# HGRN2 heads taken in pairs, with compact half-width score levels in PSUM and standing score tiles

A Trainium2 kernel in Tile, reviewed for correctness before it was run.

## The reference

~~~python
import jax, jax.numpy as jnp
from jax import lax
import numpy as np
D_MODEL = 2048
BATCH = 1
SEQ = 256
DEPTH = 2
A_WIDTH = D_MODEL // 2
A_HEADS = 8
A_HEAD_DIM = A_WIDTH // A_HEADS
GMLP_CHUNK = 128
B_WIDTH = D_MODEL // 2
B_HEAD_DIM = 128
B_HEADS = B_WIDTH // B_HEAD_DIM
HGRN_CHUNK = 64
C_HEAD_DIM = 128
C_HEADS = D_MODEL // C_HEAD_DIM
ATTN_BLOCK = 128
FFN_HIDDEN = ((8 * D_MODEL // 3 + 255) // 256) * 256
CONV_WIDTH = 3
RMS_EPS = 1e-6
N_AB = (DEPTH + 1) // 2
N_C = DEPTH // 2
AB_IN = 2 * A_WIDTH + 4 * B_WIDTH
C_IN = 4 * D_MODEL + C_HEADS
kernel_name = "hybrid_gmlp_hgrn2_fox_convffn"
def rms_norm(x, gain):
    xf = x.astype(jnp.float32)
    y = xf * lax.rsqrt(jnp.mean(xf * xf, axis=-1, keepdims=True) + RMS_EPS)
    return (y * gain.astype(jnp.float32)).astype(x.dtype)
def hgrn2(q, f_logit, i, g, lower_bound, o_gain):
    bsz, seq, _ = q.shape
    dt = q.dtype
    f32 = jnp.float32
    shp = (bsz, seq, B_HEADS, B_HEAD_DIM)
    fl = f_logit.astype(f32).reshape(shp)
    lb = lower_bound.astype(f32).reshape(B_HEADS, B_HEAD_DIM)
    log_f = jnp.logaddexp(jnp.log(lb), jnp.log1p(-lb) + jax.nn.log_sigmoid(fl))
    k = (1.0 - lb) * jax.nn.sigmoid(-fl)
    nc = seq // HGRN_CHUNK
    def chunks(t):
        return t.reshape(bsz, nc, HGRN_CHUNK, B_HEADS, -1).transpose(1, 0, 3, 2, 4)
    qc = chunks(q.astype(f32).reshape(shp))
    kc = chunks(k)
    vc = chunks(i.astype(f32).reshape(shp))
    lfc = chunks(log_f)
    mask = jnp.tril(jnp.ones((HGRN_CHUNK, HGRN_CHUNK), dtype=bool))
    def step(state, xs):
        q_c, k_c, v_c, lf_c = xs
        G = jnp.cumsum(lf_c, axis=2)
        o_inter = jnp.einsum('bhtk,bhkv->bhtv', q_c * jnp.exp(G), state)
        diff = G[:, :, :, None, :] - G[:, :, None, :, :]
        decay = jnp.exp(jnp.where(mask[:, :, None], diff, -jnp.inf))
        scores = jnp.einsum('bhtk,bhtsk,bhsk->bhts', q_c, decay, k_c)
        o_intra = jnp.einsum('bhts,bhsv->bhtv', scores, v_c)
        G_end = G[:, :, -1:, :]
        new_state = (jnp.exp(G_end[:, :, 0, :])[..., None] * state
                     + jnp.einsum('bhsk,bhsv->bhkv', k_c * jnp.exp(G_end - G), v_c))
        return new_state, o_inter + o_intra
    s0 = jnp.zeros((bsz, B_HEADS, B_HEAD_DIM, B_HEAD_DIM), f32)
    _, o = lax.scan(step, s0, (qc, kc, vc, lfc))
    o = o.transpose(1, 0, 3, 2, 4).reshape(shp)
    o = rms_norm(o, o_gain) * jax.nn.silu(g.astype(f32).reshape(shp))
    return o.reshape(bsz, seq, B_WIDTH).astype(dt)
def mixer_ab(h, w_in, sp_w, sp_b, v_gain, lower_bound, o_gain, w_out):
    bsz, seq, _ = h.shape
    cuts = [A_WIDTH, 2 * A_WIDTH, 2 * A_WIDTH + B_WIDTH,
            2 * A_WIDTH + 2 * B_WIDTH, 2 * A_WIDTH + 3 * B_WIDTH]
    u, v, q, f, i, g = jnp.split(h @ w_in, cuts, axis=-1)
    u = jax.nn.gelu(u, approximate=False)
    v = jax.nn.gelu(v, approximate=False)
    v = rms_norm(v.reshape(bsz, seq, A_HEADS, A_HEAD_DIM), v_gain.reshape(A_HEADS, A_HEAD_DIM))
    v = v.reshape(bsz, seq // GMLP_CHUNK, GMLP_CHUNK, A_HEADS, A_HEAD_DIM)
    w_causal = sp_w * jnp.tril(jnp.ones((GMLP_CHUNK, GMLP_CHUNK), sp_w.dtype))
    mixed = jnp.einsum('hts,bcshd->bcthd', w_causal, v) + sp_b.T[:, :, None]
    y_a = u * mixed.reshape(bsz, seq, A_WIDTH)
    y_b = hgrn2(q, f, i, g, lower_bound, o_gain)
    return jnp.concatenate([y_a, y_b], axis=-1) @ w_out
def mixer_c(h, w_in, b_f, q_gain, k_gain, w_out):
    bsz, seq, _ = h.shape
    shp = (bsz, seq, C_HEADS, C_HEAD_DIM)
    q, k, v, g, f = jnp.split(h @ w_in, [D_MODEL, 2 * D_MODEL, 3 * D_MODEL, 4 * D_MODEL], axis=-1)
    q = rms_norm(q.reshape(shp), q_gain)
    k = rms_norm(k.reshape(shp), k_gain)
    v = v.reshape(shp)
    log_f = jax.nn.log_sigmoid(f.astype(jnp.float32) + b_f.astype(jnp.float32))
    c = jnp.cumsum(log_f, axis=1).transpose(0, 2, 1)
    scale = C_HEAD_DIM ** -0.5
    outs = []
    for blk in range(seq // ATTN_BLOCK):
        lo, hi = blk * ATTN_BLOCK, (blk + 1) * ATTN_BLOCK
        s = jnp.einsum('bthd,bshd->bhts', q[:, lo:hi], k[:, :hi]).astype(jnp.float32) * scale
        s = s + c[:, :, lo:hi, None] - c[:, :, None, :hi]
        causal = (lo + jnp.arange(ATTN_BLOCK))[:, None] >= jnp.arange(hi)[None, :]
        p = jax.nn.softmax(jnp.where(causal, s, -jnp.inf), axis=-1).astype(v.dtype)
        outs.append(jnp.einsum('bhts,bshd->bthd', p, v[:, :hi]))
    o = jnp.concatenate(outs, axis=1).reshape(bsz, seq, D_MODEL) * jax.nn.sigmoid(g)
    return o @ w_out
def conv_ffn(h, w_up, conv_w, conv_b, w_down):
    seq = h.shape[1]
    z = h @ w_up
    zp = jnp.pad(z, ((0, 0), (CONV_WIDTH - 1, 0), (0, 0)))
    z = sum(conv_w[j] * zp[:, j:j + seq] for j in range(CONV_WIDTH)) + conv_b
    a, b = jnp.split(z, 2, axis=-1)
    return (jax.nn.silu(a) * b) @ w_down
def setup_inputs(seed: int = 0) -> dict:
    key = jax.random.key(seed)
    ks = jax.random.split(key, 20)
    f32 = jnp.float32
    def dense(k, shape, fan_in):
        return jax.random.normal(k, shape, f32) * (fan_in ** -0.5)
    def gain(k, shape):
        return 1.0 + 0.02 * jax.random.normal(k, shape, f32)
    def small(k, shape, s=0.02):
        return s * jax.random.normal(k, shape, f32)
    return {
        "x": jax.random.normal(ks[0], (BATCH, SEQ, D_MODEL), f32),
        "mix_norm": gain(ks[1], (DEPTH, D_MODEL)),
        "ab_w_in": dense(ks[2], (N_AB, D_MODEL, AB_IN), D_MODEL),
        "ab_sp_w": dense(ks[3], (N_AB, A_HEADS, GMLP_CHUNK, GMLP_CHUNK), GMLP_CHUNK),
        "ab_sp_b": small(ks[4], (N_AB, A_HEADS, GMLP_CHUNK)),
        "ab_v_norm": gain(ks[5], (N_AB, A_WIDTH)),
        "hgrn_gamma": small(ks[6], (DEPTH + 1, B_WIDTH)),
        "hgrn_o_norm": gain(ks[7], (N_AB, B_HEAD_DIM)),
        "ab_w_out": dense(ks[8], (N_AB, A_WIDTH + B_WIDTH, D_MODEL), A_WIDTH + B_WIDTH),
        "c_w_in": dense(ks[9], (N_C, D_MODEL, C_IN), D_MODEL),
        "c_b_f": small(ks[10], (N_C, C_HEADS), 0.1),
        "c_q_norm": gain(ks[11], (N_C, C_HEAD_DIM)),
        "c_k_norm": gain(ks[12], (N_C, C_HEAD_DIM)),
        "c_w_out": dense(ks[13], (N_C, D_MODEL, D_MODEL), D_MODEL),
        "ffn_norm": gain(ks[14], (DEPTH, D_MODEL)),
        "ffn_w_up": dense(ks[15], (DEPTH, D_MODEL, 2 * FFN_HIDDEN), D_MODEL),
        "ffn_conv_w": dense(ks[16], (DEPTH, CONV_WIDTH, 2 * FFN_HIDDEN), CONV_WIDTH),
        "ffn_conv_b": small(ks[17], (DEPTH, 2 * FFN_HIDDEN)),
        "ffn_w_down": dense(ks[18], (DEPTH, FFN_HIDDEN, D_MODEL), FFN_HIDDEN),
    }
def reference(x, mix_norm, ab_w_in, ab_sp_w, ab_sp_b, ab_v_norm, hgrn_gamma, hgrn_o_norm,
              ab_w_out, c_w_in, c_b_f, c_q_norm, c_k_norm, c_w_out, ffn_norm, ffn_w_up,
              ffn_conv_w, ffn_conv_b, ffn_w_down):
    lb_table = jnp.cumsum(jax.nn.softmax(hgrn_gamma.astype(jnp.float32), axis=0), axis=0)
    for l in range(DEPTH):
        j = l // 2
        h = rms_norm(x, mix_norm[l])
        if l % 2 == 0:
            h = mixer_ab(h, ab_w_in[j], ab_sp_w[j], ab_sp_b[j], ab_v_norm[j],
                         lb_table[l], hgrn_o_norm[j], ab_w_out[j])
        else:
            h = mixer_c(h, c_w_in[j], c_b_f[j], c_q_norm[j], c_k_norm[j], c_w_out[j])
        x = x + h
        h = rms_norm(x, ffn_norm[l])
        x = x + conv_ffn(h, ffn_w_up[l], ffn_conv_w[l], ffn_conv_b[l], ffn_w_down[l])
    return x
_drawn_inputs = setup_inputs
def setup_inputs(seed=0):
    import zlib
    import numpy as np
    out = dict(_drawn_inputs(seed))
    spreads = {}
    factors = {'ab_sp_b': 5.729,
     'ab_v_norm': 7.688,
     'hgrn_gamma': 8.0,
     'hgrn_o_norm': 5.718,
     'c_b_f': 5.06,
     'c_q_norm': 8.0,
     'c_k_norm': 8.0,
     'ffn_norm': 2.862,
     'ffn_conv_b': 3.042}
    for name, (base, spread) in spreads.items():
        noise = np.random.default_rng([zlib.crc32(name.encode()), seed]).standard_normal(out[name].shape)
        drawn = base * np.exp(spread * noise) if base else spread * noise
        out[name] = __import__('jax').numpy.asarray(drawn.astype(out[name].dtype))
    for name, factor in factors.items():
        out[name] = (out[name] * factor).astype(out[name].dtype)
    return out
~~~

## The kernel before

This version passed the check below.

Parts that the change does not touch are left out, as marked.

~~~python
import math
from contextlib import ExitStack
import concourse.bass as bass
import concourse.tile as tile
from concourse import mybir
from concourse._compat import with_exitstack
F32 = mybir.dt.float32
F32R = mybir.dt.float32r
BF16 = mybir.dt.bfloat16
AF = mybir.ActivationFunctionType
ALU = mybir.AluOpType
AX = mybir.AxisListType
P = 128
S = 256
D = 2048
KT = D // P
NH = 8
CH = 16
HID = 5632
HT = HID // P
STEPS = ((3, 1), (3, 1), (3, 2), (2, 0))
BLK = 32
LAG = 6
LAST = 7
WAIT = 2
JOIN = 12
HALF = 8
EPS = 1e-6
WARM = 9
HALVED = 12
AHEAD = {2: 2, 4: 4, 6: 6}
BEHIND = {6: 8, 8: 12}
LANE = 64
LEVELS = (64, 32, 16, 8, 4, 2, 1)
NL = len(LEVELS)
MCOLS = 2 * (NL + 1) * P
C_MIX, C_FFN, C_GAM = 0, 32, 64
C_ON, C_VN, C_QN, C_KN, C_BF = 88, 89, 97, 98, 99
C_CW = 100
C_CB = C_CW + 2 * 3 * 2 * HT
NPP = C_CB + 2 * 2 * HT
K_ID, K_TRI, K_CM, K_REV = 0, 128, 256, 384
NK = K_REV + P
LNEXP = "natural_log_exp_and_others"
TABLE = {AF.Ln: LNEXP, AF.Exp: LNEXP, AF.Sigmoid: "sigmoid_and_others",
         AF.Gelu: "gelu_and_others", AF.Silu: "silu_and_others"}
@with_exitstack
def tile_trunk(ctx: ExitStack, tc: tile.TileContext, x, pp_d, cst_d, mlev_d, msk_d,
               w_v, w_f, w_g, w_i, w_q, w_u, w_abo, w_cf, w_cqkv, w_cg, w_co, w_up, w_dn, spw_d, spb_d, out):
    nc = tc.nc
    V, SC, PE = nc.vector, nc.scalar, nc.tensor
    cp = ctx.enter_context(tc.tile_pool(name="cp", bufs=1))
    wp = ctx.enter_context(tc.tile_pool(name="wp", bufs=4))
    apool = ctx.enter_context(tc.tile_pool(name="ap", bufs=KT))
    tp = ctx.enter_context(tc.tile_pool(name="tp", bufs=2))
    pm = ctx.enter_context(tc.tile_pool(name="pm", bufs=4, space=bass.MemoryType.PSUM))
# ... lines 57 to 62 left out
    for c0, n in ((0, 1), (1, 1), (2, 1), (3, 1), (4, 2), (6, 2), (8, 4), (12, 4)):
        t = cp.tile([P, n, S], F32, tag=f"x{c0}", name=f"x{c0}")
        xload.append((t, c0, n))
        xT += [t[:, i] for i in range(n)]
    fetch = {c0: (t, x[:, c0:c0 + n, :]) for t, c0, n in xload}
    pp = cp.tile([P, -(-NPP // LANE) * LANE], F32, tag="pp", name="pp")
    cst = cp.tile([P, NK], F32, tag="cst", name="cst")
    ones = cp.tile([P, P], F32, tag="ones", name="ones")
    one1 = cp.tile([P, LANE], F32, tag="one1", name="one1")[:, 0:1]
# ... lines 72 to 74 left out
    V.memset(one1, 1.0)
    ident = cst[:, K_ID:K_ID + P]
    order = mybir.DependencyInfo(mybir.DependencyClass.NoSync, mybir.DependencyReason.DATA)
    epoch = {"set": None, "load": None, "ops": []}
    def act(out_, in_, func, **kw):
        name = TABLE.get(func)
        if name is not None and name != epoch["set"]:
            ld = SC.preload_act_table_set(name)
            for o in epoch["ops"]:
                tc.add_manual_dep(ld.ins, o.ins.name, order, reason="table order")
            epoch.update(set=name, load=ld, ops=[ld])
        r = SC.activation(out_, in_, func, **kw)
        if name is not None:
            tc.add_manual_dep(r.ins, epoch["load"].ins.name, order, reason="table order")
            epoch["ops"].append(r)
        return r
    def view(ap, off, *dims):
        return bass.AP(ap.tensor, ap.offset + off, [list(ap.ap[0])] + [list(d) for d in dims])
    def turned(ap):
        return view(ap, 0, (1, 2), (2, P))
    def bank(tag="px"):
        n = nm(tag)
        return small["pool"].tile([P, 512], F32, tag=tag, name=n, bufs=small[tag])
    small = {}
    def small_banks(stack, **tags):
        small.update(pool=stack.enter_context(tc.tile_pool(name=nm("px"), bufs=1, space=bass.MemoryType.PSUM)), **tags)
    flight, queue, free, soon = [], [], [], []
    def tick():
        for e in list(soon):
            if e[0] == 0:
                soon.remove(e)
                free.append(e[1])
            else:
                e[0] -= 1
        while queue and len(flight) < depth[0]:
            flight.append(queue.pop(0))
        for some in (free, flight):
            for g in list(some):
                if next(g, some) is some:
                    some.remove(g)
    depth = [2]
    def start(g):
        if next(g, g) is not g:
            free.append(g)
    def after(n, g):
        soon.append([n, g])
    def behind(r, what):
        if what in deep:
            tc.add_manual_dep(r.ins, deep[what].ins.name, order, reason="behind what was handed over")
        return r
    def act_in(*args, **kw):
        return behind(act(*args, **kw), "act")
    def copy_in(*args, **kw):
        return behind(SC.activation(*args, **kw), "act")
    def sum_in(*args):
        return behind(V.tensor_tensor(*args), "sub")
    def mm_in(*args, **kw):
        return behind(PE.matmul(*args, **kw), "main")
    def turn_in(*args):
        return behind(PE.transpose(*args), "main")
    warm = pm.tile([P, 512], F32, tag="pm", name="warm")
# ... lines 136 to 141 left out
    def in_order(r, key="dma"):
        if key in deep:
            tc.add_manual_dep(r.ins, deep[key].ins.name, order, reason="queue order")
        deep[key] = r
    def weights(src, n, rows=None, single=None):
# ... lines 147 to 151 left out
        w = pool.tile([P, n], F32, tag="w", name=nm("w"), bufs=nw)
        wh = pool.tile([P, n], F32R, tag="wh", name=nm("wh"), bufs=ns)
        wl = pool.tile([P, n], F32R, tag="wl", name=nm("wl"), bufs=ns)
# ... lines 155 to 178 left out
    def project(wsrc, acts, chunks=(8, 8), k0=0, run=2, narrow=False):
        ps = pm.tile([P, 512], F32, tag="pm", name=nm("pm"))
# ... lines 181 to 202 left out
        return ps
    def project_tok(wsrc, norm, feed=False, ps=None, part=(0, KT)):
        ps = ps or banks_for()
        k, c = part[0], 2
# ... lines 207 to 235 left out
    def banks_for():
        return [pm.tile([P, 512], F32, tag="pm", name=nm("pm")) for _ in range(2)]
    def project_four(w4, acts, n, k0=0, shift=0, ps=None, part=None):
        ps = ps or banks_for()
        for k in range(*(part or (0, n)), 2):
# ... lines 241 to 262 left out
    def transposed(src, tmp, dst, queues=None):
# ... lines 264 to 267 left out
        for a in range(4):
            for b in range(4):
                qs = queues or (nc.gpsimd, nc.gpsimd, nc.gpsimd, nc.sync)
                qs[(a + b) % len(qs)].dma_start(dst[BLK * b:BLK * (b + 1), :, a * n:(a + 1) * n],
                                  tmp[BLK * a:BLK * (a + 1), b * 4 * n:(b + 1) * 4 * n]
                                  .rearrange("p (m r) -> p m r", m=4))
    def split(dst, src, gain=None, eng=SC, turn=False):
        if turn:
            h, lo = (dst[:, i * S:(i + 1) * S].rearrange("p (t n) -> p t n", t=2) for i in range(2))
            src = turned(src)
            r = SC.activation(h, src, AF.Copy, scale=1.0 if gain is None else gain)
            if gain is None:
                V.tensor_tensor(lo, src, h.bitcast(F32), ALU.subtract)
            else:
                V.scalar_tensor_tensor(lo, src, gain, h.bitcast(F32), ALU.mult, ALU.subtract)
            return r
        elif gain is None:
            SC.activation(dst[:, 0:S], src, AF.Copy)
            V.tensor_tensor(dst[:, S:2 * S], src, dst[:, 0:S].bitcast(F32), ALU.subtract)
        else:
            if eng is SC:
                r = SC.activation(dst[:, 0:S], src, AF.Copy, scale=gain)
            else:
                r = V.tensor_scalar(dst[:, 0:S], src, gain, None, ALU.mult)
            V.scalar_tensor_tensor(dst[:, S:2 * S], src, gain, dst[:, 0:S].bitcast(F32),
                                   ALU.mult, ALU.subtract)
            return r
    def rsq(dst, src, n):
        tag = "sq" if dst.shape[-1] == S else "rm"
        cols = dst.shape[-1] if dst.shape[-1] == S else LANE // math.prod(dst.shape[1:-1])
        m, t = (tp.tile(list(dst.shape[:-1]) + [max(cols, dst.shape[-1])], F32, tag=tag, name=nm(n_))
                [..., 0:dst.shape[-1]] for n_ in ("rm", "rt"))
        V.tensor_scalar(m, src, 1.0 / n, EPS, ALU.mult, ALU.add)
        act(dst, m, AF.Ln)
        act(dst, dst, AF.Exp, scale=-0.5)
        V.scalar_tensor_tensor(t, dst, -0.5, dst, ALU.mult, ALU.mult)
        V.tensor_tensor(t, t, m, ALU.mult)
        V.scalar_tensor_tensor(dst, t, 1.5, dst, ALU.add, ALU.mult)
    def sumsq(dst, src, sq):
        V.tensor_tensor(sq, src, src, ALU.mult)
        V.tensor_reduce(dst, sq.rearrange("p (h d) -> p h d", d=P), AX.X, ALU.add)
    class Norm:
        def __init__(self, col, turn=False):
# ... lines 311 to 314 left out
            self.acc = cp.tile([P, S], F32, tag="acc", name=nm("acc"), bufs=2)
            self.n = 0
        def feed_split(self, k, eng=SC):
            a = apool.tile([P, 512], F32R, tag="a", name=nm("a"), bufs=KT)
# ... lines 319 to 321 left out
        def feed_square(self, k, eng=None):
            if self.n == 0:
                r = SC.activation(self.acc, xT[k], AF.Square)
            else:
                sq = tp.tile([P, S], F32, tag="sq", name=nm("sq"))
                r = SC.activation(sq, xT[k], AF.Square)
            if "mm" not in deep:
                tc.add_manual_dep(r.ins, deep["hold"].ins.name, order, reason="not before")
            if self.n:
                (eng or V).tensor_tensor(self.acc, self.acc, sq, ALU.add)
            self.n += 1
        def feed(self, k):
            behind(self.feed_split(k), "act")
            self.feed_square(k)
        def finish_tok(self):
            p2 = bank()
            for T in range(2):
                lhs = self.acc[:, T * P:(T + 1) * P] if not self.turn else view(self.acc, T, (2, P))
                r = PE.matmul(p2[:, 2 * T:2 * T + 2], lhs, ones[:, 0:2], start=True, stop=True)
                if "mm" in deep:
                    tc.add_manual_dep(r.ins, deep["mm"].ins.name, order, reason="not before")
                yield
            Rt = cp.tile([P, LANE], F32, tag="Rt", name=nm("Rt"), bufs=2)[:, 0:2]
            rsq(Rt, p2[:, 0:4].rearrange("p (t two) -> p t two", two=2)[:, :, 0], D)
            self.Rt = Rt
    def add_four(q, ps, z, tmp, dst, nxt):
        for T in range(2):
            SC.activation(z[:, T], ps[T], AF.Copy)
        transposed(lambda T: z[:, T], tmp, dst)
        def rest():
            for i in range(4):
                m = 4 * q + i
                sum_in(xT[m], xT[m], dst[:, i], ALU.add)
                nxt.feed(m)
                if q < 3 or i % 2:
                    yield
            if q == 3:
                for _ in range(WAIT):
                    yield
                yield from nxt.finish_tok()
        after(LAST if q == 3 else LAG + 2 if q < 2 else LAG, rest())
    def mixer_ab(norm):
        es = ExitStack()
        hp = es.enter_context(tc.tile_pool(name="hp", bufs=1))
        small_banks(es, px=2, levels=2)
        level = [bank("levels") for _ in range(2)]
        for b in level:
            V.memset(b, 0.0)
        dp = es.enter_context(tc.tile_pool(name="da", bufs=1, space=bass.MemoryType.DRAM))
        def big(n, dtype=F32):
            return hp.tile([P, 1024], dtype, tag="big", name=nm(n), bufs=NH)
        room = []
        def quad(n):
            if not room:
                t = big(n, F32R)
                room.extend((t[:, 0:512], t[:, 512:1024]))
            return room.pop(0)
        def keep(n):
            return hp.tile([P, S], F32, tag="keep", name=nm(n), bufs=2 * NH)
# ... lines 381 to 389 left out
        for g in range(2):
            ps = project_tok(w_v[g], norm, feed=g == 0)
            v = hp.tile([P, 2, 512], F32, tag="tok", name=nm("gv"), bufs=2)
            gv.append(v)
            if g == 0:
                SC.activation(v[:, 0], ps[0], AF.Copy)
                SC.activation(v[:, 1], ps[1], AF.Copy)
                queue.append(finish())
            else:
                drain()
                Rt = norm.Rt
                for T in range(2):
                    act(v[:, T], ps[T], AF.Gelu, scale=Rt[:, T:T + 1])
        A = norm.a
        def fetch_late(*args):
            r = SC.dma_start(*args)
            tc.add_manual_dep(r.ins, deep["hold"].ins.name, order, reason="queue order")
        fetch_late(cst, cst_d)
        fetch_late(pp[:, C_FFN:C_CW], pp_d[:, C_FFN:C_CW])
        wt = [hp.tile([P, 1024], F32, tag="QK", name=nm("wt"), bufs=2).rearrange("p (h c) -> p h c", h=NH)
              for _ in range(2)]
        fetch_late(wt[0], spw_d)
        fetch_late(wt[1], spb_d.partition_broadcast(P))
        fetch_late(pp[:, C_CW:NPP], pp_d[:, C_CW:NPP])
        msk = hp.tile([P, NL * P], BF16, tag="msk", name="msk")
        kst = hp.tile([P, NL * P], F32, tag="smk", name="kst", bufs=1)
        fetch_late(kst, msk_d)
        ss = hp.tile([P, LANE], F32, tag="ss", name="ss")
        def values():
            behind(V.tensor_copy(msk, kst), "sub")
            yield
            sum_in(wt[0], wt[0], cst[:, K_TRI:K_TRI + P].unsqueeze(1).to_broadcast([P, NH, P]), ALU.mult)
            yield
            for g in range(2):
                for T in range(2):
                    i = (2 * g + T) * 4
                    j = hp.tile([P, 512], F32, tag="smk", name=nm("junk"), bufs=1)
                    sum_in(j, gv[g][:, T], gv[g][:, T], ALU.mult)
                    V.tensor_reduce(ss[:, i:i + 4], j.rearrange("p (h d) -> p h d", d=P), AX.X, ALU.add)
                    yield
            rsq(ss[:, 0:2 * NH], ss[:, 0:2 * NH], P)
            for g in range(2):
                for T in range(2):
                    i = (2 * g + T) * 4
                    v4 = gv[g][:, T].rearrange("p (h d) -> p h d", d=P)
                    sum_in(v4, v4, ss[:, i:i + 4].unsqueeze(2).to_broadcast([P, 4, P]), ALU.mult)
                yield
        mg = [keep("mg") for _ in range(NH)]
        def mix(h):
            ps = bank()
            for c in range(2):
                d0 = (h % 4) * P
                mm_in(ps[:, c * P:(c + 1) * P], gv[h // 4][:, c, d0:d0 + P], wt[0][:, h],
                          start=True, stop=True)
            V.scalar_tensor_tensor(mg[h].rearrange("p (c t) -> p c t", c=2),
                                   ps[:, 0:S].rearrange("p (c t) -> p c t", c=2),
                                   pp[:, C_VN + h:C_VN + h + 1],
                                   wt[1][:, h].unsqueeze(1).to_broadcast([P, 2, P]),
                                   ALU.mult, ALU.add)
        def mixes():
            yield from values()
            for h in range(NH):
                mix(h)
                yield
        after(4, mixes())
        gam = pp[:, C_GAM:C_GAM + 3 * NH]
        gm = hp.tile([P, LANE], F32, tag="gm", name="gm")
# ... lines 457 to 459 left out
        e3 = [ge[:, i * NH:(i + 1) * NH] for i in range(3)]
        sum_in(mx, g3[0], g3[1], ALU.max)
        V.tensor_tensor(mx, mx, g3[2], ALU.max)
        for i in range(3):
            V.tensor_tensor(e3[i], g3[i], mx, ALU.subtract)
        act(ge, ge, AF.Exp)
        V.tensor_tensor(omlb, e3[1], e3[2], ALU.add)
        V.tensor_tensor(sm_, omlb, e3[0], ALU.add)
        V.reciprocal(sm_, sm_)
        V.tensor_tensor(omlb, omlb, sm_, ALU.mult)
        V.tensor_tensor(lb, e3[0], sm_, ALU.mult)
        V.tensor_scalar(lb, lb, 2.0 ** -63, None, ALU.max)
        od = dp.tile([NH, P], F32, tag="od", name="od")
        orow = hp.tile([P, NH * P], F32, tag="orow", name="orow")
        ot = hp.tile([P, LANE], F32, tag="ot", name="ot")
# ... lines 475 to 478 left out
        dgc = hp.tile([P, LANE], F32, tag="dgc", name="dgc")[:, 0:2 * NH].rearrange("p (h t) -> p h t", t=2)
        def turn(w4, late=False, use=None):
            ps = project_four(w4, A, KT)
            z = big("z").rearrange("p (t c) -> p t c", t=2)
            for T in range(2):
                SC.activation(z[:, T], ps[T], AF.Copy, scale=Rt[:, T:T + 1])
            if use is not None:
                use(z)
            t = hp.tile([P, 1024], F32, tag="QK", name=nm("turn"), bufs=2) if late else big("turn")
            t = t.rearrange("p (m t) -> p m t", m=4)
            transposed(lambda T: z[:, T], hp.tile([P, 1024], F32, tag="tmp", name=nm("tmp"), bufs=1), t)
            return t
        def natural(z):
            return view(z, 0, (1, 2), (2, P))
        lf, kq, pair = [], [], []
        def gates(h, z):
# ... lines 495 to 499 left out
            act_in(t[:, 0::2], natural(z), AF.Sigmoid, scale=-1.0)
            V.tensor_scalar(t[:, 0::2], t[:, 0::2], omlb[:, h:h + 1], None, ALU.mult)
            lf.append(l)
            kq.append(t)
        def four_gates(j, z):
            for i in range(4):
                gates(4 * j + i, z[:, i])
                yield
        yB = [None] * KT
        depth[0] = 3
        itoks, left = [], [NH]
        def hgrn(h):
            l, t = lf[h], kq[h]
            d0 = (h % 4) * P
            SC.activation(l, l, AF.Identity, bias=lb[:, h:h + 1], scale=omlb[:, h:h + 1])
            st = hp.tile([P, 2, P], F32, tag="st", name=nm("st"), bufs=3)
            V.tensor_tensor(st, ident.unsqueeze(1).to_broadcast([P, 2, P]),
                            dgc[:, h].unsqueeze(2).to_broadcast([P, 2, P]), ALU.mult)
            yield
            V.tensor_tensor(t[:, 1::2], t[:, 1::2], view(l, P, (-P, 2), (1, P)), ALU.mult)
            E = hp.tile([P, NL, 2, P], F32, tag="E", name=nm("E"), bufs=2)
            tot = l
            tots = hp.tile([P, S], F32, tag="tot", name=nm("tot"), bufs=1)
            for li in reversed(range(NL)):
                n = LEVELS[li]
                m = P // n
                for sl in range(2):
                    SC.activation(E[:, li, sl].rearrange("p (b two n) -> p b two n", two=2, n=n),
                                  view(t, 2 * P * sl, (2 * n, 64 // n), (P + n, 2), (1, n)), AF.Copy)
                if not li:
                    ends = view(t, 0, (P + n, 2), (1, n))
                    V.tensor_tensor(ends, ends, view(tot, 1, (1, 2), (0, n)), ALU.mult)
                    break
                even = view(t, 0, (2 * P, 2), (2 * n, 64 // n), (1, n))
                odd = view(t, P + n, (2 * P, 2), (2 * n, 64 // n), (1, n))
                V.tensor_tensor(even, even, view(tot, 1, (m, 2), (2, m // 2), (0, n)), ALU.mult)
                V.tensor_tensor(odd, odd, view(tot, m, (-m, 2), (2, m // 2), (0, n)), ALU.mult)
                nt = tots[:, S - 2 * m:S - m]
                V.tensor_tensor(nt, view(tot, 0, (2, m)), view(tot, 1, (2, m)), ALU.mult)
                tot = nt
                if n in (4, 16):
                    yield
            yield
            smk = hp.tile([P, NL * P], F32, tag="smk", name=nm("smk"), bufs=1)
            xps = bank()
            mm_in(xps[:, 0:P], t[:, 0], t[:, 1], start=True, stop=True)
            s128 = hp.tile([P, P], F32, tag="s128", name=nm("s128"), bufs=3)
            SC.activation(s128, xps[:, 0:P], AF.Copy)
            for c0, c1 in ((0, 4), (4, NL)):
                sps = level[c0 // 4]
                for li in range(c0, c1):
                    for g in range(2):
                        k0 = g * (P // 2)
                        q0 = P // 2 - k0 if li == 0 else k0
                        mm_in(sps[k0:k0 + P // 2, (li - c0) * P + q0:(li - c0) * P + q0 + P // 2],
                              E[:, li, 0, k0:k0 + P // 2], E[:, li, 1, q0:q0 + P // 2], start=True, stop=True)
                V.tensor_tensor(smk[:, c0 * P:c1 * P], sps[:, 0:(c1 - c0) * P],
                                msk[:, c0 * P:c1 * P], ALU.mult)
                for li in range(c0, c1):
                    n = LEVELS[li]
                    sv = view(st[:, 1], 0, (2 * n, 64 // n), (n - P, 2), (1, n))
                    V.tensor_tensor(sv, sv, smk[:, li * P:(li + 1) * P].rearrange(
                        "p (b two n) -> p b two n", two=2, n=n), ALU.add)
            yield
            yield
            yield
            op = bank()
            turn_in(op[:, S:S + P], st[:, 1], ident)
            SC.activation(st[:, 1], op[:, S:S + P], AF.Copy)
            yield
            while len(itoks) <= h // 4:
                yield
            itok = itoks[h // 4]
            i0, i1 = (itok[:, T, d0:d0 + P] for T in range(2))
            mm_in(op[:, 0:P], st[:, 0], i0, start=True, stop=True)
            PE.matmul(op[:, P:S], s128, i0, start=True, stop=False)
            PE.matmul(op[:, P:S], st[:, 1], i1, start=False, stop=True)
            so = hp.tile([P, LANE], F32, tag="so", name=nm("so"), bufs=2)[:, 0:2]
            for T in range(2):
                SC.activation(itok[:, T, d0:d0 + P], op[:, T * P:(T + 1) * P], AF.Square,
                              accum_out=so[:, T:T + 1])
            rsq(so, so, P)
            for T in range(2):
                SC.activation(itok[:, T, d0:d0 + P], op[:, T * P:(T + 1) * P], AF.Copy, scale=so[:, T:T + 1])
            left[0] -= 1
        def queries(j, z):
            while len(kq) < 4 * j + 4:
                yield
            for i in range(4):
                t = kq[4 * j + i]
                copy_in(view(t, 3 * P, (-2 * P, 2), (1, P)), natural(z[:, i]), AF.Copy)
                after((4, 3)[j] * i + 1 - i // 2, hgrn(4 * j + i))
                if i % 2:
                    yield
        keys = [None]
        def of_keys(j):
            def use(z):
                k = keys[0] = hp.tile([P, 2, 512], F32, tag="kt", name=nm("kt"))
                act(k, z, AF.Sigmoid, scale=-1.0)
                V.tensor_tensor(k, k, orow[:, 512 * j:512 * (j + 1)].unsqueeze(1)
                                .to_broadcast([P, 2, 512]), ALU.mult)
            return use
        def of_queries(j):
            def use(z):
                k = keys[0]
                for i in range(4):
                    for T in range(2):
                        kk = k[:, T, i * P:(i + 1) * P]
                        V.scalar_tensor_tensor(kk, kk, 1.0, z[:, T, i * P:(i + 1) * P], ALU.mult, ALU.mult,
                                               accum_out=dgc[:, 4 * j + i, T:T + 1])
            return use
        for j in range(2):
            after(LAG, four_gates(j, turn(w_f[4 * j:4 * j + 4], use=of_keys(j))))
            after(LAG, queries(j, turn(w_q[4 * j:4 * j + 4], use=of_queries(j))))
            ps = project_tok(w_i[j], norm)
            itok = hp.tile([P, 2, 512], F32, tag="tok", name=nm("itok"), bufs=2)
            for T in range(2):
                SC.activation(itok[:, T], ps[T], AF.Copy, scale=Rt[:, T:T + 1])
            itoks.append(itok)
        def gated(j, ps):
            z = big("zg")
            for T in range(2):
                c = slice(T * 512, (T + 1) * 512)
                act(z[:, c], ps[T], AF.Silu, scale=Rt[:, T:T + 1])
                V.tensor_tensor(z[:, c], z[:, c], itoks[j][:, T], ALU.mult)
            yield
            t = hp.tile([P, 1024], F32, tag="QK", name=nm("turn"), bufs=2).rearrange("p (m t) -> p m t", m=4)
            transposed(lambda T: z[:, T * 512:(T + 1) * 512],
                       hp.tile([P, 1024], F32, tag="tmp", name=nm("tmp"), bufs=1), t)
# ... lines 629 to 631 left out
            for i in range(4):
                y = yB[8 + 4 * j + i] = quad("yb")
                hi, lo = (y[:, c * S:(c + 1) * S].rearrange("p (t u n) -> p t u n", t=2, u=2) for c in range(2))
                copy_in(hi, view(t[:, i], 0, (2, 2), (1, 2), (4, P // 2)), AF.Copy, scale=gain)
                for u in range(2):
                    V.scalar_tensor_tensor(lo[:, :, u], view(t[:, i], u, (2, 2), (4, P // 2)), gain,
                                           hi[:, :, u].bitcast(F32), ALU.mult, ALU.subtract)
                if i % 2:
                    yield
        def spatial(j, z):
            while left[0] or j and yB[4 * j - 1] is None:
                yield
            yield
            act_in(z, z, AF.Gelu)
            yield
            for i in range(4):
                b = 4 * j + i
                m = mg[b].rearrange("p (t n) -> p t n", t=2)
                sum_in(m, m, natural(z[:, i]), ALU.mult)
                yB[b] = quad("ya")
                split(yB[b], mg[b], turn=True)
                yield
                yield
        for j in range(2):
            after(LAG, spatial(j, turn(w_u[4 * j:4 * j + 4], late=True)))
        for j in range(2):
            start(gated(j, project_four(w_g[4 * j:4 * j + 4], A, KT)))
        nxt = Norm(C_FFN, turn=True)
        for q, ps in enumerate(output(w_abo, yB, NH)):
            z = hp.tile([P, 2, 512], F32, tag="tok", name=nm("zo"), bufs=2)
            tmp = hp.tile([P, 1024], F32, tag="E", name=nm("tmp"), bufs=2)
            dst = hp.tile([P, 1024], F32, tag="QK", name=nm("turn"), bufs=2)
# ... lines 664 to 667 left out
    def mixer_c(norm):
        es = ExitStack()
        hp = es.enter_context(tc.tile_pool(name="cpool", bufs=1))
        dp = es.enter_context(tc.tile_pool(name="dp", bufs=1, space=bass.MemoryType.DRAM))
        A = norm.a
        pa, pb, n = [bank() for _ in range(2)], banks_for(), CH + 512
        def keys_gate(part):
            for k in range(*part):
                if k % 2 == 0:
                    tick()
                w = wp.tile([P, n], F32, tag="w", name=nm("w"), bufs=4)
                wh = wp.tile([P, n], F32R, tag="wh", name=nm("wh"), bufs=3)
                wl = wp.tile([P, n], F32R, tag="wl", name=nm("wl"), bufs=3)
                nc.gpsimd.dma_start(w[:, 0:CH], w_cf[:, k * P:k * P + CH])
                nc.sync.dma_start(w[:, CH:n], w_cqkv[CH // 4][:, k * 512:(k + 1) * 512])
                deep["act"] = SC.activation(wh, w, AF.Copy)
                deep["sub"] = V.tensor_tensor(wl, w, wh.bitcast(F32), ALU.subtract)
                a = norm.a[k]
                for T in range(2):
                    ah, al = a[:, T * P:(T + 1) * P], a[:, S + T * P:S + (T + 1) * P]
                    for j, (a_, t) in enumerate(((ah, wh), (ah, wl), (al, wh))):
                        begin, end = k + j == 0, k == KT - 1 and j == 2
                        PE.matmul(pa[T][:, 0:CH + S], a_, t[:, 0:CH + S], start=begin, stop=end)
                        deep["main"] = PE.matmul(pb[T][:, 0:S], a_, t[:, CH + S:n], start=begin, stop=end)
        first = banks_for()
        for part, other in (((0, JOIN), (0, HALF)), ((JOIN, KT), (HALF, KT))):
            project_tok(w_cqkv[0], norm, ps=first, part=part)
            keys_gate(other)
        drain()
        depth[0] = 2
        Rt = norm.Rt
        yB = []
        gq = hp.tile([P, LANE], F32, tag="gq", name="gq")[:, 0:1]
        V.tensor_scalar(gq, pp[:, C_QN:C_QN + 1], float(P) ** -0.5, None, ALU.mult)
        ct = hp.tile([P, 2, 2 * CH], F32, tag="ct", name="ct")[..., 0:CH]
        cb = hp.tile([P, CH * S], F32, tag="big", name="cb").rearrange("p (h s) -> p h s", s=S)
        def rows(to, of):
            behind(V.memset(to[:, 0, 0:1], 0.0), "sub")
            nc.gpsimd.dma_start(to, of)
            yield
        def forget():
            f, fa, fc, on = (hp.tile([P, S], F32, tag=t, name=t)[0:CH] for t in ("f", "fa", "fc", "on"))
            ft = hp.tile([P, 2, LANE], F32, tag="ft", name="ft")
            V.memset(on, 1.0)
            for T in range(2):
                SC.activation(ft[:, T, 0:CH], pa[T][:, 0:CH], AF.Copy, scale=Rt[:, T:T + 1])
            yield
            yield
            ps = bank()
            for T in range(2):
                turn_in(ps[0:CH, T * P:(T + 1) * P], ft[:, T, 0:CH], ident)
            behind(V.tensor_scalar(f, ps[0:CH, 0:S], pp[0:CH, C_BF:C_BF + 1], None, ALU.add), "sub")
            yield
            copy_in(fa, f, AF.Abs)
# ... lines 722 to 724 left out
            V.scalar_tensor_tensor(f, f, 0.0, fa, ALU.min, ALU.subtract)
            V.tensor_tensor_scan(fc, on, f, 0.0, ALU.mult, ALU.add)
            cd = dp.tile([CH, S], F32, tag="cd", name="cd")
            nc.gpsimd.dma_start(cd, fc)
            for g in range(4):
                c = slice(4 * g, 4 * g + 4)
                after(5 + 8 * g, rows(cb[:, c], cd[c].partition_broadcast(P)))
            yield
            ps = bank()
            for T in range(2):
                turn_in(ps[:, T * CH:(T + 1) * CH], fc[:, T * P:(T + 1) * P], ident[0:CH, 0:CH])
            V.tensor_copy(ct, ps[:, 0:2 * CH].rearrange("p (t c) -> p t c", t=2))
        left = [CH]
        os_ = []
        def attend(h, q, k, v, o):
            d0 = (h % 4) * P
            while ready[0] < 2 * (h // 4 + 1):
                yield
            qk = hp.tile([P, 2, S], F32, tag="qk", name=nm("qk"), bufs=2)
            for j, (t, g) in enumerate(((q, gq), (k, pp[:, C_KN:C_KN + 1]))):
                copy_in(qk[:, j].rearrange("p (t n) -> p t n", t=2), turned(t[:, h % 4]), AF.Copy, scale=g)
            yield
            sp = bank()
            mm_in(sp[:, 0:P], qk[:, 0, 0:P], qk[:, 1, 0:P], start=True, stop=True)
            mm_in(sp[:, P:3 * P], qk[:, 0, P:S], qk[:, 1], start=True, stop=True)
            sc = hp.tile([P, 3, P], F32, tag="sc", name=nm("sc"), bufs=3)
            scf = sc.rearrange("p a b -> p (a b)")
            V.scalar_tensor_tensor(scf[:, 0:P], sp[:, 0:P], ct[:, 0, h:h + 1], cb[:, h, 0:P],
                                   ALU.add, ALU.subtract)
            V.scalar_tensor_tensor(scf[:, P:3 * P], sp[:, P:3 * P], ct[:, 1, h:h + 1], cb[:, h],
                                   ALU.add, ALU.subtract)
            V.tensor_tensor(sc[:, 0::2], sc[:, 0::2], cst[:, K_CM:K_CM + P].unsqueeze(1)
                            .to_broadcast([P, 2, P]), ALU.add)
            mxs = hp.tile([P, LANE], F32, tag="mxs", name=nm("mxs"), bufs=2)[:, 0:2]
            sms = hp.tile([P, LANE], F32, tag="sms", name=nm("sms"), bufs=4)[:, 0:2]
# ... lines 760 to 769 left out
            for b in range(3):
                r = turn_in(pps[:, b * P:(b + 1) * P], sc[:, b], ident)
                tc.add_manual_dep(r.ins, last.ins.name, order, reason="in a row")
            pt = hp.tile([P, 3 * P], F32, tag="pt", name=nm("pt"), bufs=2)
# ... lines 774 to 783 left out
        def piece(tag, bufs):
            return hp.tile([P, 1024], F32, tag=tag, name=nm(tag), bufs=bufs).rearrange("p (t c) -> p t c", t=2)
# ... lines 786 to 790 left out
        def turn(z, t):
            ss = hp.tile([P, 2, LANE // 2], F32, tag="ss", name=nm("ss"), bufs=2)[..., 0:4]
            for T in range(2):
                s = hp.tile([P, 512], F32, tag="junk", name=nm("junk"), bufs=1)
# ... lines 795 to 830 left out
        def gate(q, z):
# ... lines 832 to 842 left out
            for i in range(4):
                if not room:
                    tag, n = ("big", 8) if not yB else ("o", 2)
                    w = hp.tile([P, n * 512], F32R, tag=tag, name=nm("yc"), bufs=1 if n > 2 else CH // 4)
# ... lines 847 to 867 left out
    def ffn(l, norm, last):
        es = ExitStack()
        hp = es.enter_context(tc.tile_pool(name="fp", bufs=1))
        deep.update(pool=es.enter_context(tc.tile_pool(name="fw", bufs=1)), turn=0)
        A = norm.a
        depth[0] = 4
        nxt = None if last else Norm(C_MIX + KT)
        def room():
            return (hp.tile([P, 1024], F32, tag="tmp", name=nm("tmp"), bufs=1),
                    hp.tile([P, 4, S], F32, tag="zt", name=nm("zt"), bufs=2))
        def four(j0, ps=None):
            ps = ps or project_four(w_up[l, j0:j0 + 4], A, KT)
            tmp, zt = room()
            def empty():
                while norm.Rt is None:
                    yield
                z = [hp.tile([P, 512], F32, tag="z", name=nm("z"), bufs=2) for _ in range(2)]
# ... lines 885 to 890 left out
        def conv(z, j, half):
# ... lines 892 to 895 left out
            c = hp.tile([P, S], F32, tag="conv", name=nm("conv"), bufs=6)
# ... lines 897 to 900 left out
        def up(j0):
# ... lines 902 to 913 left out
            def fill():
                yield from eb
                for i in range(4):
                    b = conv(zb[:, i], HT + j0 + i, 1)
                    V.tensor_tensor(b, b, ca[i], ALU.mult)
                    t = hp.tile([P, 512], F32R, tag="hid", name=nm("hid"), bufs=20)
# ... lines 920 to 923 left out
        y = hp.tile([P, 2, D], F32, tag="y", name=nm("y"))
        def add_y(q, finish):
# ... lines 926 to 929 left out
            def rest():
                for i in range(4):
                    m = 4 * q + i
                    r = sum_in(xT[m], xT[m], zt[:, i], ALU.add)
                    if end:
                        deep["early"] = r
                        tc.add_manual_dep(r.ins, deep["sum"].ins.name, order, reason="after an earlier sum")
# ... lines 937 to 962 left out
        def down(k0, hid, first, final):
            n = len(hid)
            for q in range(4):
                if last and final and q == 3:
                    for m in range(4 * q, KT):
# ... lines 968 to 970 left out
                        if not end:
                            t = tp.tile([P, S], F32, tag="ev", name=nm("ev"), bufs=3)
# ... lines 973 to 976 left out
                        if end:
                            tc.add_manual_dep(r.ins, deep["early"].ins.name, order, reason="last")
# ... lines 979 to 1032 left out
def kernel(**inputs):
# ... lines 1034 to 1051 left out
    cst, mlev, msk = _constants(np)
    def ab(part):
        c = "uvqfig".index(part) * (D // 2)
        return a["ab_w_in"][0][:, c:c + D // 2]
# ... lines 1056 to 1073 left out
    for name, v in arrays.items():
        v = np.ascontiguousarray(v)
        feed[f"in_{name}"] = v
        args.append(nc.dram_tensor(f"in_{name}", v.shape, F32, kind="ExternalInput").ap())
    args.append(nc.dram_tensor("out", (P, KT, S), F32, kind="ExternalOutput").ap())
# ... lines 1079 to 1083 left out
~~~

## The change

The change packs each head's seven intra-chunk score levels into 64 columns apiece, so one PSUM bank holds a whole head and two heads can be multiplied in one run on the tensor engine. The bottom six levels are masked, folded with a single reduction, and sent to the two triangles with one multiply by a mask built once. The top level needs no mask and is copied straight to its quadrant. Four standing score tiles are zeroed once, the vector engine does fewer instructions per head, and the start times of the heads are set again to suit the pairs.

~~~diff
--- before.py
+++ after.py
@@ -10,8 +10,9 @@
 AF = mybir.ActivationFunctionType
 ALU = mybir.AluOpType
 AX = mybir.AxisListType
 P = 128
+HP = P // 2
 S = 256
 D = 2048
 KT = D // P
 NH = 8
@@ -30,8 +31,9 @@
 HALVED = 12
 AHEAD = {2: 2, 4: 4, 6: 6}
 BEHIND = {6: 8, 8: 12}
 LANE = 64
+START = ((1, 4, 12, 15), (1, 3, 9, 11))
 LEVELS = (64, 32, 16, 8, 4, 2, 1)
 NL = len(LEVELS)
 MCOLS = 2 * (NL + 1) * P
 C_MIX, C_FFN, C_GAM = 0, 32, 64
@@ -364,10 +366,8 @@
         es = ExitStack()
         hp = es.enter_context(tc.tile_pool(name="hp", bufs=1))
         small_banks(es, px=2, levels=2)
         level = [bank("levels") for _ in range(2)]
-        for b in level:
-            V.memset(b, 0.0)
         dp = es.enter_context(tc.tile_pool(name="da", bufs=1, space=bass.MemoryType.DRAM))
         def big(n, dtype=F32):
             return hp.tile([P, 1024], dtype, tag="big", name=nm(n), bufs=NH)
         room = []
@@ -410,14 +410,30 @@
               for _ in range(2)]
         fetch_late(wt[0], spw_d)
         fetch_late(wt[1], spb_d.partition_broadcast(P))
         fetch_late(pp[:, C_CW:NPP], pp_d[:, C_CW:NPP])
-        msk = hp.tile([P, NL * P], BF16, tag="msk", name="msk")
+        msk = hp.tile([P, NL - 1, HP], BF16, tag="msk", name="msk")
+        tri = hp.tile([P, 2, HP], F32, tag="tri", name="tri")
+        eye = hp.tile([P, HP], F32, tag="eye", name="eye")
+        sts = [hp.tile([P, 2, P], F32, tag=f"st{i}", name=f"st{i}") for i in range(4)]
         kst = hp.tile([P, NL * P], F32, tag="smk", name="kst", bufs=1)
         fetch_late(kst, msk_d)
         ss = hp.tile([P, LANE], F32, tag="ss", name="ss")
         def values():
-            behind(V.tensor_copy(msk, kst), "sub")
+            full = kst.rearrange("p (l c) -> p l c", l=NL)
+            for g in range(2):
+                k = slice(g * HP, (g + 1) * HP)
+                behind(V.tensor_copy(msk[k], full[k, 1:, k]), "sub")
+            sum_in(eye, ident[:, 0:HP], ident[:, HP:P], ALU.add)
+            yield
+            behind(V.memset(tri, 0.0), "sub")
+            for li in range(1, NL):
+                n = LEVELS[li]
+                part = view(tri[:, 1], 0, (2 * n, 32 // n), (n - HP, 2), (1, n))
+                V.tensor_tensor(part, part, msk[:, li - 1].rearrange("p (b two n) -> p b two n", two=2, n=n), ALU.add)
+            yield
+            for st in sts:
+                behind(V.memset(st, 0.0), "sub")
             yield
             sum_in(wt[0], wt[0], cst[:, K_TRI:K_TRI + P].unsqueeze(1).to_broadcast([P, NH, P]), ALU.mult)
             yield
             for g in range(2):
@@ -505,17 +521,19 @@
             for i in range(4):
                 gates(4 * j + i, z[:, i])
                 yield
         yB = [None] * KT
-        depth[0] = 3
+        depth[0] = 4
         itoks, left = [], [NH]
+        made, crossed = {}, {}
         def hgrn(h):
             l, t = lf[h], kq[h]
             d0 = (h % 4) * P
             SC.activation(l, l, AF.Identity, bias=lb[:, h:h + 1], scale=omlb[:, h:h + 1])
-            st = hp.tile([P, 2, P], F32, tag="st", name=nm("st"), bufs=3)
-            V.tensor_tensor(st, ident.unsqueeze(1).to_broadcast([P, 2, P]),
-                            dgc[:, h].unsqueeze(2).to_broadcast([P, 2, P]), ALU.mult)
+            st = sts[h % 4]
+            dg = hp.tile([P, 2, HP], F32, tag="dg", name=nm("dg"), bufs=4)
+            V.tensor_tensor(dg, eye.unsqueeze(1).to_broadcast([P, 2, HP]),
+                            dgc[:, h].unsqueeze(2).to_broadcast([P, 2, HP]), ALU.mult)
             yield
             V.tensor_tensor(t[:, 1::2], t[:, 1::2], view(l, P, (-P, 2), (1, P)), ALU.mult)
             E = hp.tile([P, NL, 2, P], F32, tag="E", name=nm("E"), bufs=2)
             tot = l
@@ -539,42 +557,64 @@
                 tot = nt
                 if n in (4, 16):
                     yield
             yield
-            smk = hp.tile([P, NL * P], F32, tag="smk", name=nm("smk"), bufs=1)
-            xps = bank()
-            mm_in(xps[:, 0:P], t[:, 0], t[:, 1], start=True, stop=True)
-            s128 = hp.tile([P, P], F32, tag="s128", name=nm("s128"), bufs=3)
-            SC.activation(s128, xps[:, 0:P], AF.Copy)
-            for c0, c1 in ((0, 4), (4, NL)):
-                sps = level[c0 // 4]
-                for li in range(c0, c1):
-                    for g in range(2):
-                        k0 = g * (P // 2)
-                        q0 = P // 2 - k0 if li == 0 else k0
-                        mm_in(sps[k0:k0 + P // 2, (li - c0) * P + q0:(li - c0) * P + q0 + P // 2],
-                              E[:, li, 0, k0:k0 + P // 2], E[:, li, 1, q0:q0 + P // 2], start=True, stop=True)
-                V.tensor_tensor(smk[:, c0 * P:c1 * P], sps[:, 0:(c1 - c0) * P],
-                                msk[:, c0 * P:c1 * P], ALU.mult)
-                for li in range(c0, c1):
-                    n = LEVELS[li]
-                    sv = view(st[:, 1], 0, (2 * n, 64 // n), (n - P, 2), (1, n))
-                    V.tensor_tensor(sv, sv, smk[:, li * P:(li + 1) * P].rearrange(
-                        "p (b two n) -> p b two n", two=2, n=n), ALU.add)
+            made[h] = t, E
+            if h % 2 == 0:
+                while h + 1 not in made:
+                    yield
+                yield
+                xps = bank()
+                for i in range(2):
+                    ti = made[h + i][0]
+                    r = mm_in(xps[:, i * P:(i + 1) * P], ti[:, 0], ti[:, 1], start=True, stop=True)
+                    if i:
+                        tc.add_manual_dep(r.ins, last.ins.name, order, reason="one run")
+                    last = r
+                for i in range(2):
+                    Ei = made[h + i][1]
+                    for li in range(NL):
+                        for g in range(2):
+                            k, q0 = slice(g * HP, (g + 1) * HP), (g if li else 1 - g) * HP
+                            r = mm_in(level[i][k, li * HP:(li + 1) * HP], Ei[:, li, 0, k],
+                                      Ei[:, li, 1, q0:q0 + HP], start=True, stop=True)
+                            if not (li or g):
+                                tc.add_manual_dep(r.ins, last.ins.name, order, reason="one run")
+                    last = r
+                crossed[h] = crossed[h + 1] = xps
+            while h not in crossed:
+                yield
+            i = h % 2
+            s128 = hp.tile([P, 2, P], F32, tag="s128", name=nm("s128"), bufs=2)
+            SC.activation(s128[:, 0], crossed[h][:, i * P:(i + 1) * P], AF.Copy)
+            if i:
+                yield
+            for g in range(2):
+                k = slice(g * HP, (g + 1) * HP)
+                SC.activation(st[k, g, HP - g * HP:P - g * HP], level[i][k, 0:HP], AF.Copy)
+            smk = hp.tile([P, NL - 1, HP], F32, tag="smk", name=nm("smk"), bufs=1)
+            V.tensor_tensor(smk, level[i][:, HP:NL * HP].rearrange("p (l c) -> p l c", l=NL - 1), msk, ALU.mult)
+            own = hp.tile([P, HP], F32, tag="own", name=nm("own"))
+            V.tensor_reduce(own, smk.rearrange("p l c -> p c l"), AX.X, ALU.add)
+            both = smk[:, 0:2]
+            V.tensor_tensor(both, own.unsqueeze(1).to_broadcast([P, 2, HP]), tri, ALU.mult)
+            for g in range(2):
+                k = slice(g * HP, (g + 1) * HP)
+                V.tensor_tensor(st[k, :, k], both[k], dg[k], ALU.add)
             yield
             yield
             yield
             op = bank()
             turn_in(op[:, S:S + P], st[:, 1], ident)
-            SC.activation(st[:, 1], op[:, S:S + P], AF.Copy)
+            SC.activation(s128[:, 1], op[:, S:S + P], AF.Copy)
             yield
             while len(itoks) <= h // 4:
                 yield
             itok = itoks[h // 4]
             i0, i1 = (itok[:, T, d0:d0 + P] for T in range(2))
             mm_in(op[:, 0:P], st[:, 0], i0, start=True, stop=True)
-            PE.matmul(op[:, P:S], s128, i0, start=True, stop=False)
-            PE.matmul(op[:, P:S], st[:, 1], i1, start=False, stop=True)
+            PE.matmul(op[:, P:S], s128[:, 0], i0, start=True, stop=False)
+            PE.matmul(op[:, P:S], s128[:, 1], i1, start=False, stop=True)
             so = hp.tile([P, LANE], F32, tag="so", name=nm("so"), bufs=2)[:, 0:2]
             for T in range(2):
                 SC.activation(itok[:, T, d0:d0 + P], op[:, T * P:(T + 1) * P], AF.Square,
                               accum_out=so[:, T:T + 1])
@@ -587,9 +627,9 @@
                 yield
             for i in range(4):
                 t = kq[4 * j + i]
                 copy_in(view(t, 3 * P, (-2 * P, 2), (1, P)), natural(z[:, i]), AF.Copy)
-                after((4, 3)[j] * i + 1 - i // 2, hgrn(4 * j + i))
+                after(START[j][i] - i // 2, hgrn(4 * j + i))
                 if i % 2:
                     yield
         keys = [None]
         def of_keys(j):
@@ -650,9 +690,10 @@
                 sum_in(m, m, natural(z[:, i]), ALU.mult)
                 yB[b] = quad("ya")
                 split(yB[b], mg[b], turn=True)
                 yield
-                yield
+                if i % 2:
+                    yield
         for j in range(2):
             after(LAG, spatial(j, turn(w_u[4 * j:4 * j + 4], late=True)))
         for j in range(2):
             start(gated(j, project_four(w_g[4 * j:4 * j + 4], A, KT)))
~~~

## The check

The check is the build for the chip, then a run in the instruction-level simulator with its race detector on. The run must end, and the outputs must be finite and agree with the reference within bounds. The ways it can end:

A. it passes
B. a data race: two accesses to the same memory (SBUF, PSUM or DRAM) that nothing orders, a PSUM bank conflict among them
C. a semaphore race: a wait that different increments can meet, or an increment or clear that is not ordered with a wait and can change what the wait sees
D. deadlock or hang: instructions wait on each other for ever, whether the build finds the cycle, the simulator stops, or the run times out
E. NaN or inf turns up in an output or on the way
F. wrong values: finite, but they differ from the reference by more than the check allows
G. a read of memory that was never written or still holds another tile's data, or an access out of bounds
H. the build refuses the kernel: no space, an operand or instruction that the hardware rules do not allow, or a check of the builder such as low-precision accumulation
I. the chip stops the program with an error

## The review, before the run

**Level layout.** For each head, `level[i][k, li * HP:(li + 1) * HP]` is written for 7 levels and both partition halves. That fills columns 0 to 447 on all 128 partitions. The reads are `level[i][k, 0:HP]` and `level[i][:, HP:NL * HP]`, so removing the memset exposes no unwritten byte. The operand choice `(g if li else 1 - g) * HP` gives the old `q0`. Every matmul has `start=True` and nothing accumulates, so the written-bits do not matter.

**Algebra.** The old `sv` view sent even column blocks to `st[:, 1]` and odd ones to `st[:, 0]`. `part` does the same inside `tri` with `n - HP`; its smallest offset, HP + n - HP = n, is in bounds.
- Below level 0 all pairs lie in the diagonal quadrants, and each off-diagonal place belongs to one level. The reduction therefore adds one nonzero and five zeros, which is exact.
- Level 0 covers rows 0–63 × columns 64–127 and the mirror quadrant, where its mask is all ones. The copies target `st[0:64, 0, 64:128]` and `st[64:128, 1, 0:64]`, which is right.
- `eye` folds the identity, so `dg` lands on the diagonal. The zero quadrants survive because the transpose now goes to `s128[:, 1]`, not back into `st`.

**Reuse of the level banks.** `level` is one fixed pair of tiles, so the next pair's matmuls must be traced after both heads' reads. Let q be the tick of the first `queries` step.
- A head starts at q + 1 + START and enters `made` four ticks later: h0 at q+6, h1 at q+9.
- h0 precedes h1 in `free`, so it sees `made` at q+10 and multiplies at q+11. h1 reads its level at q+12.
- The second pair multiplies at q+22. For j=1 the pairs fall at q'+10 and q'+18, with h5 reading at q'+11. All are ordered.

**Slots.**
- `E` (2): both are held for a pair. E2 is first written at q+14, after q+11; for j=1, E6 at q'+11, after q'+10.
- `px` (2): the order is xps01, op0, op1, xps23. xps01 is freed by two ACT copies that need no later bank.
- `s128` (2): s128 of h2 waits only on op0's matmuls, and op0 has its bank by then. No cycle.
- `tot` (1): h5 starts two ticks after h4, but h4's last use comes earlier in the same tick.
- `sts[h % 4]`: h0 finishes reading near q+15; h4 writes at q'+10.
- `gv` and `itok` share `tok`: the longer `values` ends `mixes` at tick 22 against `itok` near 24, assuming eight ticks per projection.

**Downstream.** h7 ends at q'+23 where it used to end at q'+19. With eight ticks per projection that is tick 70, before `gated(0)` near 72. The shorter `spatial` puts `yB[7]` at tick 82, as before.

**Engines.** Paired SBUF inputs start on the same partition (`both[k]`, `dg[k]`). The bank `level[i]` is now read by ScalarE and VectorE. The Trainium skill's PSUM page counts read against read in one bank and quadrant as a collision, so this relies on Tile ordering any same-bank pair of two engines within a tensor, which its tracker does. `behind` and the "one run" edges all point backward in trace order.

**Least trust: SBUF space.** Old `st`, `msk` and `s128` take 3072 + 1792 + 1536 = 6400 bytes per partition. New `sts`, `dg`, `s128`, `msk`, `tri`, `eye` and `own` take 4096 + 2048 + 2048 + 768 + 512 + 256 + 256 = 9984, which is 3584 more. `smk` saves nothing, since `kst` still sizes its tag. A tally of the visible pools, assuming `w` tiles of 1024 columns, gives about 212.7 thousand bytes. The Trainium skill's SBUF page leaves about 208 KiB, or 212,992. That is very tight, with some lines hidden. The half-width `dg` and two-deep `s128` look sized to fit.

Chances: A 72%, B 6%, C 1%, D 5%, E 2%, F 4%, G 2%, H 7%, I 1%.

Forecast: A

## The result

The version passed the check. It also gave the right result on a Trainium2 chip.

## Which parts matter

Each of these was run through the same check:

- the change without its part at lines 515 to 562 (from `st = hp.tile([P, 2, P], F32, tag="st", name=nm("st"), bufs=3)`) of the kernel before: was refused by the build ("IndexError: slice (Some(0), Some(512), None) for dimension 1 is out of range [0, 6] for [128, 6, 64] /   line 497, in turn: ps = project_four(w4, A, KT) /   line 243, in project_four: tick()")
- the change without its part at lines 568 to 576 (from `SC.activation(st[:, 1], op[:, S:S + P], AF.Copy)`) of the kernel before: was refused by the build ("AssertionError: matmul output partition dimension mismatch: expected 256 (lhsT free dimension), but got 128 /   line 497, in turn: ps = project_four(w4, A, KT) /   line 243, in project_four: tick()")

## Why

The whole version passed the simulator check and gave the right result on a Trainium2 chip. The two partial runs were both refused at build, so they test operand shapes and nothing about order in time. The tracing below is read from the code.

**The parts that must move together.** With the old head body kept, the build stopped at a slice from 0 to 512 on a `[128, 6, 64]` tile. That is the old `msk[:, c0 * P:c1 * P]` meeting the new three-dimensional `msk`. With the old tail kept, the matmul was refused because it "expected 256 (lhsT free dimension), but got 128". There `s128` had become `[P, 2, P]` while the call still passed all of it.

**The dropped memset.** The old matmuls left parts of each `level` bank unwritten and the multiply read across them, so the zeros were needed. Now `level[i][k, li * HP:(li + 1) * HP]` writes columns 0 to 447 on both partition halves, and the reads end at `NL * HP` = 448. A read of the whole bank would meet columns 448 to 511, never written (not run).

**The standing score tiles.** Each head writes the two diagonal quadrants of both planes of `st`, and one off-diagonal quadrant per plane. The other quadrant stays zero from the one memset. This holds because the transpose is copied to `s128[:, 1]`. Copying it back into `st[:, 1]`, as before, would put transposed values in the zero quadrant, and head 4, which takes `sts[0]` again, would inherit them. With the shapes made to match, that would give finite wrong values (not run).

**The shared banks.** Tile orders conflicting accesses in the order the generators trace them, so a pair's matmuls must be traced after the previous pair's reads. With q the first step of `queries(0, …)`, the first pair multiplies at q+11 and head 1 reads its bank at q+12. The second pair multiplies at q+22. In the second group the numbers are q'+10, q'+11 and q'+18. No explicit wait guards this; within each group the numbers in `START` give the distance.

**The wait inside a pair.** `while h + 1 not in made` ends as long as ticks go on, because the `queries` step that starts an even head also starts its partner, and `free` has no depth limit.

**Slots.** `E` has two buffers and a pair holds both. Head 2 asks for a third at q+14, after the matmuls at q+11; head 6 asks at q'+11, after q'+10. `tot` has one buffer: head 5 takes it at q'+5, in the tick of head 4's last use, and head 4 runs first in `free`. Starting head 5 a tick sooner would trace its write before that use; whether the scheduler could still place it is not run.

**An unguarded consumer.** `gated(j, …)` multiplies by `itoks[j]` without testing `left`. Assuming eight ticks per projection, head 7 finishes near tick 70 and `gated(1, …)` begins near tick 80. Much later starts would trace its multiply before those values are normalised, but `spatial` waits for `left`, so `yB[0]` would still be `None` when `output` slices it and the trace would stop (not run).

**Numbers.** Below level 0 each off-diagonal place belongs to one level, so the reduction adds one term and zeros.

**Not settled.** No run isolates `START`, `depth[0] = 4`, the memset or the shorter `spatial`. The build shows that SBUF suffices, but not by how much.

## On a chip

The check counts a PSUM bank conflict as a data race, and it passed. The point matters because `level[i]` is now read by ScalarE and VectorE; the Trainium skill's page on PSUM says even two reads in one bank and quadrant collide on hardware. The run on a Trainium2 chip gave the right result, which agrees with those accesses being kept apart. It is one result, and the state of earlier kernels on that core is not shown.

## The review in hindsight

The forecast was right. What decided it was the tick count under "Reuse of the level banks", which showed the second pair's matmuls at q+22, after head 1's read at q+12. It was joined by the finding that columns 0 to 447 are all written and that the zero quadrants survive because the transpose goes to `s128[:, 1]`.

One step was loose. The review set the end of head 7 at "tick 70, before `gated(0)` near 72". But `gated(0, …)` multiplies by `itoks[0]`, which heads 0 to 3 write, and head 3 ends near tick 50. Head 7 matters to `gated(1, …)`, one projection later, so the margin is about ten ticks rather than two. The conclusion stands, with more room than was claimed.

The space estimate was marked as resting on hidden lines, and the build accepted the kernel.

## What to carry to other kernels

When a buffer changes shape or layout, follow every use of it: both partial versions here were refused because one old use met a new shape. When a memset is removed, list the columns and partitions the new code writes and compare them with every read. When generators share fixed tiles, count the steps at which each one is traced, because Tile orders conflicting accesses in that order and a start table may be the only thing that keeps it right.
